# A change to a kernel

A Trainium2 kernel in raw Bass. Each change is traced through the code before it is run; then its result is given, and at the end why.

## The inputs

From the reference program:

~~~python
D_MODEL = 1024
BATCH = 1
SEQ = 1024
DEPTH = 2
DEC_BATCH = 8
DEC_SEQ = 4
PAST_LEN = 8192
PAGE_SIZE = 128
N_EVEN = (DEPTH + 1) // 2
N_ODD = DEPTH // 2
H_A = 4
DK_A = 128
DV_A = 128
CONV_W = 4
CHUNK_A = 64
G_B = 4
DG_B = 128
CHUNK_B = 128
H_C = 4
DK_C = 128
DV_C = 256
CHUNK_C = 64
D_FF = 4 * D_MODEL
EPS = 1e-6
QK_A = H_A * DK_A
V_A = H_A * DV_A
CONV_CH = 2 * QK_A + V_A
W_B = G_B * DG_B
D_IN_EVEN = CONV_CH + V_A + 2 * H_A + 2 * W_B
D_MIX_EVEN = V_A + W_B
QK_C = H_C * DK_C
V_C = H_C * DV_C
D_IN_ODD = 2 * QK_C + V_C + 2 * H_C + V_C
kernel_name = 'hybrid_gdn_sgu_mlstm_step'
~~~

The reference program's inputs, by name, type and shape:

~~~text
x_prompt: float32 [1, 1024, 1024]
x_sample: float32 [8, 4, 1024]
state_gdn: float32 [1, 8, 4, 128, 128]
state_gdn_conv: float32 [1, 8, 3, 1536]
state_mlstm_c: float32 [1, 8, 4, 128, 256]
state_mlstm_n: float32 [1, 8, 4, 128]
state_mlstm_m: float32 [1, 8, 4]
norm_g: float32 [2, 4, 1024]
w_in_even: float32 [1, 1024, 3080]
conv_w: float32 [1, 4, 1536]
a_log: float32 [1, 4]
dt_bias: float32 [1, 4]
gdn_norm_g: float32 [1, 128]
sgu_norm_g: float32 [1, 4, 128]
sgu_w: float32 [1, 4, 128, 128]
sgu_b: float32 [1, 4, 128]
w_out_even: float32 [1, 1024, 1024]
w_in_odd: float32 [1, 1024, 3080]
gate_b_odd: float32 [1, 8]
mlstm_norm_g: float32 [1, 256]
w_out_odd: float32 [1, 1024, 1024]
w_ff1: float32 [2, 1024, 4096]
w_ff2: float32 [2, 4096, 1024]
~~~

## The kernel

This version passes the check below. Parts that the changes do not touch are left out, as marked.

~~~python
from contextlib import ExitStack
import concourse.bass as bass
from concourse import mybir
F32 = mybir.dt.float32
F32R = mybir.dt.float32r
ALU = mybir.AluOpType
ACT = mybir.ActivationFunctionType
P = 128
D = 1024
KT = D // P
NP = 1024
NB, LS = 8, 4
NS = NB * LS
T = NP + NS
TILES = NP // P
H = 4
DFF = 4 * D
CONVW = 4
NCONV = 12
NCH = 24
# ... lines 21 to 25 left out
LEVELS = 7
LEVELS_S = 2
FG = 8
FK = 4
GN = (512, 512 + NS)
G0 = (0, 512)
PARTS = (((0, 512),), ((0, 272), (272, 272)))
PIECES = (4, 4)
# ... lines 34 to 41 stand in the diff
         ("post", 0, 1, 3, "A"), ("pre", 1, 1, 0, "A"), ("post", 1, 0, 1, "B"), ("pre", 1, 0, 2, "B"),
         ("post", 1, 1, 1, "B"), ("pre", 1, 1, 2, "B"), ("post", 1, 0, 3, "A"), ("post", 1, 1, 3, "B")]
PRE = [e for e, n in enumerate(NORMS) if n[0] == "pre"]
POST = [e for e, n in enumerate(NORMS) if n[0] == "post"]
# ... lines 46 to 55 left out
class Plan:
    def __init__(self):
        self.units, self.order, self.jobs = [], [], {}
        self.schedule()
        self.count()
    def unit(self, kind, l, g, a, k=0):
        u = len(self.units)
        self.units.append((kind, l, g, a, k))
        rows = [[("d", u, p)] for p in range(PIECES[g])]
# ... lines 65 to 72 left out
    def linear(self, kind, l, g, seq=None, gate=None):
        rows = []
        for i, c in enumerate(seq or range(NCH if kind == "in" else KT)):
            rows += self.unit(kind, l, g, c)
            if i == gate:
                rows[-1].append(("gate", l, g))
        return rows
    def ff(self, l, g, f0=0, f1=FG):
        rows = []
        for f in range(f0, f1):
            for k in range(FK):
                rows += self.unit("f1", l, g, f, k)
            for k in range(FK):
                rows += self.unit("f2", l, g, f, k)
        return rows
    def mix(self, rows, side):
        done = 0
        for i, row in enumerate(rows):
            self.order += row
            upto = (i + 1) * len(side) // len(rows)
            self.order += side[done:upto]
            done = upto
        self.order += side[done:]
    def norm(self, e, squares=True):
        kind = NORMS[e][0]
        out = [("sq", e, c) for c in range(KT)] if squares and e > 1 else []
        out += [("rx", e)] * (e < 2) + [("on", e)]
        nxt = e + 1 if kind == "post" and e < 14 else None
        for c in range(KT):
            out.append(("ap" if kind == "post" else "pr", e, c))
            if nxt is not None and c:
                out.append(("sq", nxt, c - 1))
        if nxt is not None:
            out.append(("sq", nxt, KT - 1))
            out += self.norm(nxt, False)
        return out
# ... lines 109 to 144 left out
    def ml(tiles):
        out = []
        for t in tiles:
            out += [("mx", t), ("rest",), ("rest",)]
            if t < TILES:
                out += [("m", t, s) for s in ("mA", "mB", "mC", "mD", "mE", "mF")]
            else:
                out += [("m", t, s) for s in ("mA", "mB", "mC")]
                for h in range(H):
                    out += [("ms", "num", h, 0), ("ms", "dc", h, 0), ("rest",), ("ms", "dc", h, 1), ("rest",)]
                out += [("ms", "end", 0, 0), ("rest",), ("rest",), ("m", t, "mF")]
        return out
    def schedule(self):
        add = self.order.extend
        rest = lambda n: [("rest",)] * n
# ... lines 160 to 171 stand in the diff
        side += [("gp", 1, 3)] + self.gdn(range(4, 8))[1:] + self.gdn_sample()
        rows = self.linear("out", 0, 0)
        for q in range(3):
            rows[8 * q + 7].append(("misc", f"tail{q}"))
        self.mix(rows, side[:22])
# ... lines 177 to 203 stand in the diff
                add([("yl", item[2])])
    def count(self):
        slot, last, rank = 0, {}, 0
        evac = {"act_evac": 0, "dve_evac": 0}
        begun, self.ends = set(), {}
        for item in self.order:
# ... lines 210 to 242 left out
            self.ends[item] = [(item[1], o) if item[0] == "d" else o for o in ended]
        self.in_rank, self.ff1_rank, self.after_conv = {}, {}, set()
# ... lines 245 to 251 stand in the diff
PLAN = Plan()
def build(nc, x_prompt, x_sample, state_gdn, state_gdn_conv, state_mlstm_c, state_mlstm_n, state_mlstm_m,
# ... lines 254 to 257 left out
    with ctx:
        sems = {}
        def S(name):
            if name not in sems:
                sems[name] = ctx.enter_context(nc.semaphore(name))
            return sems[name]
# ... lines 264 to 271 left out
        arena = sb("arena", [P, 12608])
# ... lines 273 to 276 left out
        hf2 = sb("hf2", [P, 2, GN[1]])
        xl = sb("xl", [P, 2, GN[1]])
        ident = sb("ident", [P, P])
# ... lines 280 to 291 left out
        par = sb("par", [P, P])
# ... lines 293 to 313 left out
        def carve(region, *shapes, at=0):
            out = []
            for shape in shapes:
                size = 1
                for s in shape:
                    size *= s
                v = region[:, at:at + size]
                if len(shape) > 1:
                    names = "abcd"[:len(shape)]
                    v = v.rearrange("p (" + " ".join(names) + ") -> p " + " ".join(names),
                                    **dict(zip(names, shape)))
                out.append(v)
                at += size
            assert at <= region.shape[1], at
            return out
        xc2, pout2, sgw_in, tails, csT, before3, tail_tm = carve(
            ffh, (2, XR), (2, GN[1]), (H, P), (NCONV, 27), (NCONV, 24), (NCONV, 3), (512,))
        def ACC(name, g):
            region = accA if name == "A" else arena
            return region[:, 0:KT * GN[g]].rearrange("p (k n) -> p k n", k=KT)
# ... lines 334 to 339 stand in the diff
            n = P if t < TILES else NS
            keys = ["X", "QH", "SQ", "RB", "DT", "QD", "XX", "RW", "KD", "RU", "VB"]
            shapes = [(NCH, n), (8, n), (8, n), (8, n), (H, n), (H, n), (2, 4, n)] + [(H, P)] * 4
# ... lines 343 to 368 left out
        def M4(i):
            return MB[:, i, :].rearrange("p (h n) -> p h n", h=4)
# ... lines 371 to 375 left out
        def tok(t):
            g = 0 if t < 4 else 1
            n = P if t < TILES else NS
            c0 = t * P - G0[g]
# ... lines 380 to 386 left out
        xd = [nc.dram_tensor(f"xd{g}", (KT, P, GN[g]), F32) for g in range(2)]
        w_in = [w_in_even, w_in_odd]
        w_out = [w_out_even, w_out_odd]
        spill_rank = {e: [x for x in PRE if NORMS[x][2] == NORMS[e][2]].index(e) + 1 for e in PRE}
        x_from = {e: max(x for x in PRE if x < e and NORMS[x][2] == NORMS[e][2]) for e in POST}
# ... lines 392 to 394 left out
        def mixed(name, v):
            return v + LEFT.get(name, 0)
        def evac_wait(eng, key):
            sem, v = PLAN.jobs[key]["read"]
            eng.wait_ge(S(sem), v)
        block = ctx.enter_context(nc.Block())
        @block.sync
        def _(sp):
            def x_load(t):
                if t >= 4:
                    sp.wait_ge(S("x_turned"), t - 3)
                    sp.wait_ge(S("x_squared"), t - 3)
# ... lines 407 to 410 left out
            sp.dma_start(x_tm[0:NS, 4, :], x_sample.rearrange("b s d -> (b s) d")).then_inc(S("x_loaded4"), 16)
            for u, (kind, l, g, a, k) in enumerate(PLAN.units):
# ... lines 413 to 416 left out
                else:
                    w = {"in": w_in[l][0], "out": w_out[l][0], "f1": w_ff1[l]}[kind] if kind != "f1" else w_ff1[l]
                    c0 = (a * FK + k) * P if kind == "f1" else a * P
# ... lines 420 to 422 left out
                if u >= 2:
                    sp.wait_ge(S("w_split"), u - 1)
                sp.dma_start(dst.rearrange("p (a b) -> p a b", a=src.shape[1]), src)\
                    .then_inc(S(f"w_loaded{u % 2}"), 16)
# ... lines 427 to 436 stand in the diff
                return pe.matmul(out, lhsT, rhs, start=start, stop=stop)
            def begin(key):
                for other in PLAN.jobs[key]["before"]:
                    evac_wait(pe, other)
# ... lines 441 to 444 left out
            def inputs_ready(kind, l, g, t):
                if kind == "in":
                    e = {(0, 0): 0, (0, 1): 1, (1, 0): 5, (1, 1): 9}[l, g]
                    pe.wait_ge(S("h_split"), KT * PRE.index(e) + t + 1)
                elif kind == "f1":
                    e = {(0, 0): 3, (0, 1): 7, (1, 0): 11, (1, 1): 13}[l, g]
                    pe.wait_ge(S("h_split"), KT * PRE.index(e) + t + 1)
                elif kind == "out" and t == 0:
                    pe.wait_ge(S("g_lo"), mixed("lo", GT[g][1]) if l else GT[g][1])
            def piece(u, p):
# ... lines 455 to 461 left out
                for i, (o, t) in enumerate(steps[p * per:(p + 1) * per]):
                    key = (u, o)
                    if o not in begun:
                        begun.add(o)
                        begin(key)
# ... lines 467 to 473 stand in the diff
                    end = max(b for a_, b in steps if a_ == o)
                    for n, (w, x) in enumerate(((whi, xh), (whi, xlow), (wlo, xh))):
                        for q, (c0, c1) in enumerate(PARTS[g]):
                            last = mm(DB[:, bank + q, 0:c1 - c0] if g == 0 else DB[:, bank + q, 0:272],
# ... lines 478 to 497 left out
            def misc(name):
# ... lines 499 to 536 left out
            def gate(l, g):
# ... lines 538 to 541 left out
                for i, t in enumerate(range(*GT[g])):
                    _, c, n = tok(t)
# ... lines 544 to 548 left out
            def gdn_prep(g, i):
                t0 = GT[g][0]
                if i == 1:
# ... lines 552 to 563 left out
                    if g:
                        smp = cols[0:NS, TILES, 5, :]
# ... lines 566 to 569 left out
                elif i == 2:
                    pe.wait_ge(S("gc_ready"), 2 * g + 1)
                    for j, t in enumerate(range(*GT[g])):
                        n = tok(t)[2]
                        b, c = (1, j * P) if t < TILES else (2, 0)
                        last = pe.transpose(MB[0:H, b, c:c + n], cols[0:n, t, 0, :], ident[0:n, 0:n])
                    last.then_inc(S("gc_rows"), 1)
            def gdn(t, step, q):
                m = gdn_map(t)
# ... lines 579 to 585 stand in the diff
                    w("sq")
                    if t in (0, 4):
# ... lines 588 to 632 left out
                elif step == "la":
                    for p in range(2):
                        w("inv", base + 2 * q - 1 + p)
# ... lines 636 to 650 stand in the diff
                    w("inv", base + 2 * lv)
                    for h in range(H):
                        last = mm(M4(3)[:, h, 0:n], m["RW"][0:n, h, :], m["XiT"](h))
# ... lines 654 to 717 left out
            def ml_prep(g, i):
# ... lines 719 to 726 left out
                elif i == 6:
                    pe.wait_ge(S("m_lw"), g + 1)
                    for j, t in enumerate(range(*GT[g])):
                        _, c, n = tok(t)
# ... lines 731 to 739 left out
            def ml(t, step):
# ... lines 741 to 829 left out
            def y_last(c):
                x = ACC("B", 1)
                pe.wait_ge(S("x_new"), KT * POST.index(15) + c + 1)
                if c == 0:
                    pe.wait_ge(S("y_cpA"), 4)
                    pe.wait_ge(S("y_cpB"), 4)
                for t in range(4, TILES):
                    last = pe.transpose(y_bank(t - 4, c // 4)[:, c % 4, :], x[:, c, tok(t)[1]], ident[:, :])
                if c % 4 == 3:
                    last.then_inc(S("y_turned"), 1)
                if c == KT - 1:
                    for k in range(2):
                        pe.wait_ge(S("y_cpA"), 6)
                        pe.wait_ge(S("y_cpB"), 6)
                        for q in range(4):
                            last = pe.transpose(y_bank(k, 0)[0:NS, q, :], x[:, 4 * k + q, tok(TILES)[1]], ident[:, :])
                    last.then_inc(S("y_turned"), 1)
# ... lines 847 to 874 left out
        def _(act):
            steps_done, logs = [0], [True]
            def A_(out, in_, func, **how):
                if func in (ACT.Ln, ACT.Exp) and not logs[0]:
                    act.preload_act_table_set("natural_log_exp_and_others")
                    logs[0] = True
                elif func in (ACT.Silu, ACT.Gelu, ACT.Sigmoid):
                    logs[0] = False
                return act.activation(out, in_, func, **how)
# ... lines 884 to 889 left out
            def hi(u):
# ... lines 891 to 895 left out
                A_(whi[:, u % 2, :], wst[:, u % 2, :], ACT.Copy).then_inc(S("w_hi"), 1)
            def done(key):
                act.wait_ge(S("job_done"), PLAN.jobs[key]["done"])
            def in_end(u, l, g, c):
                i = PLAN.in_rank[u]
                b, n = i % 2, GN[g]
                if l == 0 and c < NCONV:
                    ci = g * NCONV + c
                    if ci >= 2:
                        act.wait_ge(S("conv_done"), ci - 1)
# ... lines 906 to 908 left out
                    row, bank = xc2[:, ci % 2], PLAN.jobs[u, 0]["bank"]
                    if c == 0:
                        evac_wait(act, ("misc", "par"))
# ... lines 912 to 920 left out
                else:
                    if l == 0:
                        func = (ACT.Silu if c < 16 else ACT.Gelu) if g == 0 else ACT.Copy
                    else:
                        func = ACT.Copy if c < 16 else ACT.Sigmoid
                    if i >= 2:
# ... lines 927 to 933 stand in the diff
            def unit_end(key):
                u = key[0]
                kind, l, g, a, k = PLAN.units[u]
                if kind == "in":
                    in_end(u, l, g, a)
                elif kind == "out":
                    name = OUT_ACC[l, g]
                    if a == 0:
                        if (l, g) == (0, 0):
                            act.wait_ge(S("spilled0"), 16 * spill_rank[0])
# ... lines 944 to 949 left out
                    A_(like(ACC(name, g)[:, a, :], g), out_of(key, g), ACT.Copy).then_inc(S("act_evac"), 1)
                elif kind == "f1":
# ... lines 952 to 962 left out
                    evac_wait(act, key)
# ... lines 964 to 983 left out
            def misc(name):
# ... lines 985 to 1078 left out
            def gdn(t, step, q):
# ... lines 1080 to 1122 left out
                elif step == "kT":
                    w("kT")
                    w("vT")
                    for h in range(H):
                        last = A_(m["RU"][0:n, h, :], M4(3)[0:n, h, :], ACT.Copy, scale=cols[0:n, t, 1, h:h + 1])
                    s(last, "ru")
                    for h in range(H):
# ... lines 1130 to 1135 stand in the diff
                elif step == "vn":
                    w("vnew")
                    s(A_(m["VN"], M4(1), ACT.Copy), "vns")
# ... lines 1139 to 1154 left out
            def gdn_sample(step, j):
# ... lines 1156 to 1160 left out
                elif step == "end":
                    act.wait_ge(S("g_ofb"), TILES + 1)
                    A_(hhi[1][:, 4:8, tok(TILES)[1]], m["X"][:, 16:20], ACT.Copy).then_inc(S("g_hib"), 1)
                    out_squares(TILES)
            def ml_prep(g, i):
                if i == 0:
                    softplus("g_softplus", "z_ready", 2 + g)
                elif i == 1:
                    act.wait_ge(S(f"spilled{1 - g}"), 16 * spill_rank[(7, 11)[g]])
# ... lines 1170 to 1190 left out
            def ml(t, step):
                m = ml_map(t)
                g, c, n = tok(t)
                w = lambda name, v=t + 1: act.wait_ge(S("g_" + name), mixed(name, v))
                s = lambda ins, name: ins.then_inc(S("g_" + name), 1)
                if step == "mB":
                    w("bcW")
                    s(A_(m["E"], M4(3)[:, :, 0:n], ACT.Exp), "E")
                    w("dtu")
                    s(A_(m["WTm"][0:n], m["WTm"][0:n], ACT.Exp), "DTe")
                elif step == "mC":
                    w("vT")
                    for q in range(2):
                        last = A_(V1[0:n, 2 * q:2 * q + 2, 0:DV],
                                  MB[0:n, 1 + q, :].rearrange("p (h v) -> p h v", h=2), ACT.Copy)
                    s(last, "vb")
                elif step == "mD":
                    w("num")
                    for h in range(H):
                        A_(small[:, 1, h:h + 1], MB[:, h, DV:DV + 1], ACT.Abs)
                        last = A_(m["HN"][:, h], MB[:, h, 0:DV], ACT.Square, accum_out=small[:, 0, h:h + 1])
                    s(last, "oss")
                    head_rms(t, n)
                elif step == "mF":
                    w("ofa")
                    w("ofb")
                    s(A_(hhi[g][:, :, c], m["X"][:, 16:24], ACT.Copy), "hi")
# ... lines 1218 to 1221 left out
            def ml_sample(step, h, half):
                m = ml_map(TILES)
                if step == "num":
                    act.wait_ge(S("ms_num"), h + 1)
                    A_(m["HN"][0:NS, h], MB[0:NS, 0, 0:DV + 1], ACT.Copy).then_inc(S("ms_kept"), 1)
# ... lines 1227 to 1234 left out
            def y_out(t):
# ... lines 1236 to 1239 left out
                else:
                    act.wait_ge(S(f"cs_out{t % 2}"), 64)
                    act.wait_ge(S(f"cs_out{1 - t % 2}"), 64)
                A_(ystage[0:n, t % 2, 0:512], MB[0:n, 2 * (t % 2), :], ACT.Copy).then_inc(S("y_cpA"), 1)
            def y_last(c):
                if c % 4 < 3:
                    return
                half = c // 4
                act.wait_ge(S("y_turned"), 5 + half)
                for i in (0, 2):
                    if half == 0:
                        act.wait_ge(S(f"y_stored{i % 2}"), 32)
                    A_(ystage[:, i, half * 512:half * 512 + 512].rearrange("p (h n) -> p h n", h=4), y_bank(i, half),
                       ACT.Copy).then_inc(S("y_cpA"), 1)
                if half:
                    act.wait_ge(S("y_turned"), 7)
                    A_(ystage[0:NS, 4, 0:512].rearrange("p (h n) -> p h n", h=4), y_bank(0, 0)[0:NS], ACT.Copy)\
# ... lines 1257 to 1263 stand in the diff
                        hi(item[1] + 1)
                    for key in PLAN.ends[item]:
# ... lines 1266 to 1297 left out
        def _(dve):
            TT, STT = dve.tensor_tensor, dve.scalar_tensor_tensor
            steps_done = [0]
            def link(ins):
                steps_done[0] += 1
                ins.then_inc(S("dve_step"), 1)
                dve.wait_ge(S("dve_step"), steps_done[0])
# ... lines 1305 to 1308 left out
            def lo(u):
# ... lines 1310 to 1318 left out
            def h1_rest(u):
                f = PLAN.ff1_rank[u]
                _, l, g, a, k = PLAN.units[u]
                n = GN[g]
                r = relu2[:, f % 2, 0:n]
# ... lines 1324 to 1352 stand in the diff
                else:
                    dve.tensor_copy(tails[:, c, 0:3], row[:, 512:515])
                    dve.tensor_copy(tails[:, c, 3:27].rearrange("p (b s) -> p b s", s=3), smp[:, :, LS:LS + 3])\
                        .then_inc(S("conv_done"), 1)
            def unit_begin(u):
                kind, l, g, a, k = PLAN.units[u]
                if kind == "f1" and k or kind == "f2" and k == 0:
                    h1_rest(u - 1)
                lo(u + 1)
            def unit_end(key):
# ... lines 1363 to 1371 stand in the diff
                        if oc == 0:
                            e = {(0, 0): 3, (0, 1): 5, (1, 0): 9, (1, 1): 13}[l, g]
                            dve.wait_ge(S(f"spilled{NORMS[e][2]}"), 16 * spill_rank[e])
                        done(key)
                        dve.tensor_copy(v, out_of(key, g)).then_inc(S("dve_evac"), 1)
                    else:
                        done(key)
                        TT(v, out_of(key, g), v, ALU.add).then_inc(S("dve_evac"), 1)
# ... lines 1380 to 1383 left out
            def square(e, c):
# ... lines 1385 to 1387 left out
                if c == 0:
                    done(("on", e - 1))
                    ins = dve.tensor_copy(ssum[:, 0:n], sq2[:, 0, 0:n])
                else:
                    dve.wait_ge(S("squares_added"), r)
                    ins = TT(ssum[:, 0:n], ssum[:, 0:n], sq2[:, c % 2, 0:n], ALU.add)
                ins.then_inc(S("squares_added"), 1)
            def row_norm(e):
# ... lines 1396 to 1399 left out
                for t in range(*GT[e]):
                    _, c, n = tok(t)
                    last = dve.tensor_scalar(ssum[0:n, c], ident[0:n, 0:n], ssx[0:n, t:t + 1], None, ALU.mult)
                last.then_inc(S("diag"), 1)
            def apply(e, c):
                kind, l, g, q, name = NORMS[e]
                n = GN[g]
                r = POST.index(e)
                x = ACC(name, g)[:, c, :]
                if c == 0:
                    dve.wait_ge(S("rstd"), e - 1)
# ... lines 1411 to 1419 stand in the diff
                if c == 0:
                    if e < 2:
                        evac_wait(dve, ("on", e))
                    else:
                        dve.wait_ge(S("rstd"), e - 1)
                    if e == 0:
                        evac_wait(dve, ("misc", "par"))
                def rest(k):
                    dve.wait_ge(S("h_hi"), KT * PRE.index(e) + k + 1)
                    TT(hlo[g][:, k, :], hf2[:, k % 2, 0:n], hhi[g][:, k, :].bitcast(F32), ALU.subtract)\
                        .then_inc(S("h_split"), 1)
                if c >= 2:
                    dve.wait_ge(S("h_split"), KT * PRE.index(e) + c - 1)
# ... lines 1433 to 1438 left out
            def misc(name):
# ... lines 1440 to 1448 left out
            def gate(l, g):
                if g == 0:
                    dve.wait_ge(S("wg_hi_ready"), l + 1)
                    TT(wg_lo, wg[:, :, :], wg_hi.bitcast(F32), ALU.subtract).then_inc(S("wg_split"), 1)
# ... lines 1453 to 1496 left out
            def gdn(t, step, q):
# ... lines 1498 to 1500 left out
                lv = LEVELS if t < TILES else LEVELS_S
                base, basex = t * 2 * LEVELS, t * 2 * (LEVELS - 1)
# ... lines 1503 to 1510 left out
                elif step == "dec":
                    mp, mn = (maskpos, masknegT) if n == P else (maskposS, masknegTS)
# ... lines 1513 to 1538 left out
                elif step == "l0":
# ... lines 1540 to 1543 left out
                    for p in range(2):
                        w("t2s", base + 1 + p)
                        s(TT(m["XX"][0:n, p, 2:4], bcm(ident[0:n, 0:n], [n, 2, n]), m["T2"][0:n, 2 * p:2 * p + 2],
                             ALU.subtract), "inv")
                elif step == "la":
                    for p in range(2):
                        w("t2", base + 2 * q + 1 + p)
# ... lines 1551 to 1561 stand in the diff
                        TT(m["QDM"], m["QD"].unsqueeze(2).broadcast_to([P, H, NB, NS]),
                           colmask[:, :, :].unsqueeze(1).broadcast_to([P, H, NB, NS]), ALU.mult)\
# ... lines 1564 to 1615 left out
            def ml_prep(g, i):
# ... lines 1617 to 1665 left out
                elif i == 5:
                    dve.wait_ge(S("m_keep_in"), g + 1)
                    parts = [(tiles, 0, 4, [H, 4, P])] + ([(seqs, 4, 4 + NB, [H, NB, LS])] if g else [])
# ... lines 1669 to 1675 left out
            def ml(t, step):
# ... lines 1677 to 1730 left out
            def ml_sample(step, h, half):
                m = ml_map(TILES)
                n = NS
                if step == "dc":
# ... lines 1735 to 1741 left out
                    for b in range(4):
# ... lines 1743 to 1745 left out
                        STT(cs, cs, keepb[:, h, 4 + k:5 + k], MB[:, 1 + (4 * r + b) % 3, 0:DV + 1],
                            ALU.mult, ALU.add).then_inc(S("ms_upd"), 1)
# ... lines 1748 to 1753 left out
            def y_out(t):
# ... lines 1755 to 1761 left out
                dve.tensor_copy(ystage[0:n, t % 2, 512:1024], MB[0:n, 2 * (t % 2) + 1, :]).then_inc(S("y_cpB"), 1)
            def y_last(c):
                if c % 4 < 3:
                    return
                half = c // 4
                dve.wait_ge(S("y_turned"), 5 + half)
                for i in (1, 3):
                    if half == 0:
                        dve.wait_ge(S(f"y_stored{i % 2}"), 32)
                    dve.tensor_copy(ystage[:, i, half * 512:half * 512 + 512].rearrange("p (h n) -> p h n", h=4),
                                    y_bank(i, half)).then_inc(S("y_cpB"), 1)
                if half:
                    dve.wait_ge(S("y_turned"), 7)
                    dve.tensor_copy(ystage[0:NS, 4, 512:1024].rearrange("p (h n) -> p h n", h=4), y_bank(1, 0)[0:NS])\
                        .then_inc(S("y_cpB"), 1)
# ... lines 1777 to 1781 left out
            dve.memset(gtmp[:, :, :], 0.0)
            dve.memset(xc2[:, :, 0:3], 0.0)
# ... lines 1784 to 1794 stand in the diff
                    x_in(item[1])
                elif item[0] == "misc":
                    misc(item[1])
# ... lines 1798 to 1824 left out
        def _(pool):
            dma = pool.dma_start
# ... lines 1827 to 1830 left out
            def step(ins):
                steps_done[0] += 1
                ins.then_inc(S("const_step"), 1)
# ... lines 1834 to 1903 left out
            def send(u, l, g, c):
                i = PLAN.in_rank[u]
                n = GN[g]
                dma(proj[l][c, :, G0[g]:G0[g] + n], pout2[:, i % 2, 0:n]).then_inc(S(f"stored{i % 2}"), 16)
            def unit_end(key):
                u = key[0]
                kind, l, g, a, k = PLAN.units[u]
# ... lines 1911 to 1924 stand in the diff
                g = NORMS[e][2]
                r = POST.index(e)
                n = GN[g]
                if c == 0:
                    pool.wait_ge(S(f"spilled{g}"), 16 * spill_rank[x_from[e]])
# ... lines 1930 to 1940 stand in the diff
                        pool.wait_ge(S("x_cpB"), GT[g][1])
                    else:
                        pool.wait_ge(S("x_new"), KT * (POST.index(e - 1) + 1))
                    dma(xd[g][:, :, :].rearrange("k p n -> p k n"), ACC(name, g)).then_inc(S(f"spilled{g}"), 16)
            def gdn_x(t, late):
# ... lines 1946 to 1950 left out
                if late:
                    if t:
                        pool.wait_ge(S("g_lo"), t)
# ... lines 1954 to 1958 left out
                if t == 0:
                    pool.wait_ge(S("spilled1"), 16)
                    pool.wait_ge(S("h_split"), 2 * KT)
                    evac_wait(pool, ("misc", "csT"))
                    evac_wait(pool, ("misc", "par"))
                if t in (0, 4):
                    for b in range(2):
                        pool.wait_ge(S(f"stored{b}"), 16 * (len(SEQ_A) // 2, (NCH + len(SEQ_1)) // 2)[tok(t)[0]])
# ... lines 1967 to 1969 left out
                if t == TILES:
                    pool.wait_ge(S("g_lo"), t)
# ... lines 1972 to 2012 left out
            def cs_load(h):
                cs = ml_map(TILES)["CS"][:, h % 2]
                dma(cs[:, :, 0:DV], state_mlstm_c[0, :, h].rearrange("b k v -> k b v")).then_inc(S(f"ms_in{h % 2}"), 16)
# ... lines 2016 to 2018 left out
            def ml_x(t):
                g, c, n = tok(t)
                if t in (0, 4):
                    pool.wait_ge(S(f"spilled{1 - g}"), 16 * spill_rank[(7, 11)[g]])
# ... lines 2023 to 2026 left out
                if t:
                    pool.wait_ge(S("g_lo"), mixed("lo", t))
                dma(ml_map(t)["X"], proj[1][:, :, t * P:t * P + n].rearrange("c p t -> p c t")).then_inc(S("m_xin"), 16)
# ... lines 2030 to 2032 left out
            def ml(t, name):
                if t == TILES - 1 and name == "mF":
                    pool.wait_ge(S("g_state"), mixed("state", TILES + 1))
                    dma(c_p[0, 0].rearrange("h k v -> k h v"), CN[:, :, 0:DV]).then_inc(S("state_out"), 16)
                    with nc.allow_non_contiguous_dma("512 numbers"):
                        dma(n_p[0, 0].rearrange("h k -> k h").unsqueeze(2), CN[:, :, DV:DV + 1])\
                            .then_inc(S("state_out"), 16)
            def ml_sample(name, h, half):
                if name == "dc" and half:
                    cs = ml_map(TILES)["CS"][:, h % 2]
                    pool.wait_ge(S("ms_upd"), (h + 1) * NB)
                    dma(c_s[0, :, h].rearrange("b k v -> k b v"), cs[:, :, 0:DV]).then_inc(S(f"cs_out{h % 2}"), 16)
                    with nc.allow_non_contiguous_dma("1024 numbers"):
                        dma(n_s[0, :, h].rearrange("b k -> k b").unsqueeze(2), cs[:, :, DV:DV + 1])\
                            .then_inc(S(f"cs_out{h % 2}"), 16)
                    if h < 2:
                        pool.wait_ge(S(f"cs_out{h}"), 32)
                        cs_load(h + 2)
            def y_out(t):
                n = tok(t)[2]
                pool.wait_ge(S("y_cpA"), t + 1)
# ... lines 2054 to 2068 stand in the diff
                if item[0] == "d":
                    for key in PLAN.ends[item]:
                        unit_end(key)
                elif item[0] == "misc" and item[1].startswith("tail"):
                    q = int(item[1][-1])
                    evac_wait(pool, item)
                    dma(conv_p[0, 0][:, q * 512:(q + 1) * 512], tail_tm[0:3]).then_inc(S("tails_out"), 16)
                    dma(conv_s[0].rearrange("b j c -> (b j) c")[:, q * 512:(q + 1) * 512], tail_tm[3:27])\
                        .then_inc(S("tails_out"), 16)
# ... lines 2078 to 2085 stand in the diff
                    gdn_x(item[1], True)
                elif item[0] == "g":
# ... lines 2088 to 2096 left out
                elif item[0] == "m":
                    ml(*item[1:])
                elif item[0] == "ms":
# ... lines 2100 to 2107 stand in the diff
            for k in range(2):
                pool.wait_ge(S(f"gs_out{k}"), 32)
# ... lines 2110 to 2116 stand in the diff
_OUTS = [(1, 1024, 1024), (8, 4, 1024), (1, 1, 4, 128, 128), (1, 8, 4, 128, 128), (1, 1, 3, 1536), (1, 8, 3, 1536),
         (1, 8, 4, 512), (1, 1, 4, 128, 256), (1, 8, 4, 128, 256), (1, 1, 4, 128), (1, 8, 4, 128), (1, 1, 4),
         (1, 8, 4)]
def kernel(**inputs):
# ... lines 2121 to 2126 left out
    for name in _INS:
        a = _np.ascontiguousarray(inputs[name])
        arrays[f"in_{name}_dram"] = a
        args.append(nc.dram_tensor(f"in_{name}_dram", a.shape, _mybir.dt.from_np(a.dtype), kind="ExternalInput").ap())
    for i, shape in enumerate(_OUTS):
        args.append(nc.dram_tensor(f"out_{i}_dram", shape, _mybir.dt.float32, kind="ExternalOutput").ap())
# ... lines 2133 to 2135 left out
~~~

## The check

Each version is built for the chip and then run in the instruction-level simulator with its race detector on. The run must end, and the outputs must be finite and agree with the reference within bounds. A version can fail by a data race, a semaphore race, a deadlock, NaN or inf, wrong values, a read of memory that it has not written, or a refusal by the build. The simulator fills memory that was never written with NaN and refuses most reads of bytes that still belong to an earlier tile.

## Change 1, to the kernel above

~~~diff
--- before.py
+++ after.py
@@ -34,8 +34,9 @@
 GT = ((0, 4), (4, TILES + 1))
 SEQ_A = [0, 20, 1, 21, 2, 22, 3, 4, 5, 6, 7, 8, 9, 10, 11, 23]
 SEQ_B = list(range(12, 20))
-SEQ_1 = [c for i in range(8) for c in (i, (20, 21, 22, 23, 12, 13, 14, 15)[i])] + [8, 9, 10, 11]
+SEQ_1 = [0, 20, 1, 21, 2, 22, 3, 23, 4, 5, 12, 6, 7, 13, 8, 9, 14, 10, 11, 15]
 SEQ_2 = [16, 17, 18, 19]
+SEQ_3 = list(range(16, NCH)) + list(range(16))
 XR = 3 + 512 + NB * (3 + LS)
 NORMS = [("pre", 0, 0, 0, "A"), ("pre", 0, 1, 0, "B"), ("post", 0, 0, 1, "A"), ("pre", 0, 0, 2, "A"),
          ("post", 0, 0, 3, "A"), ("pre", 1, 0, 0, "A"), ("post", 0, 1, 1, "B"), ("pre", 0, 1, 2, "B"),
@@ -160,12 +161,12 @@
         add([("x", t) for t in range(4)] + [("misc", "par")])
         add(self.norm(0))
         side = [("x", t) for t in range(4, TILES + 1)] + [("misc", "csT")] + self.norm(1) + rest(3)
-        self.mix(self.linear("in", 0, 0, SEQ_A, 2), side)
+        self.mix(self.linear("in", 0, 0, SEQ_A, 10), side)
         side = [("gp", 0, 0), ("gx", 0), ("misc", "sgw")] + rest(1) + [("gp", 0, 1)] + rest(1) + [("gp", 0, 2)]
         side += rest(1) + [("gp", 0, 3)] + self.gdn(range(0, 4))[1:]
         late = side.index(("gx2", 0))
         self.mix(self.linear("in", 0, 0, SEQ_B), side[:late])
-        rows = self.linear("in", 0, 1, SEQ_1, 2)
+        rows = self.linear("in", 0, 1, SEQ_1, 8)
         self.mix(rows[:-3], side[late:])
         self.mix(rows[-3:], [])
         side = [("gp", 1, 0), ("gx", 4)] + rest(2) + [("gp", 1, 1)] + rest(1) + [("gp", 1, 2)] + rest(1)
@@ -177,27 +178,28 @@
         norm = self.norm(2, False)
         on2, on3 = norm.index(("on", 2)), norm.index(("on", 3))
         held, rows = self.linear("in", 0, 1, SEQ_2), self.ff(0, 0)
-        self.mix(held[:2], [])
-        self.mix(held[2:], norm[on2:on3 + 3])
+        self.mix(held[:4], [])
+        self.mix(held[4:], norm[on2:on3 + 3])
         for p in range(4):
             add(rows[p] + norm[on3 + 3 + 2 * p:on3 + 5 + 2 * p])
         self.mix(rows[4:-8], side[22:])
         self.mix(rows[-8:], [])
         self.mix(self.linear("out", 0, 1), rest(2) + self.norm(4, False))
-        self.mix(self.linear("in", 1, 0, None, 3), self.norm(6) + rest(20))
+        prep = lambda g: sum([[("mp", g, i), ("rest",)] for i in range(8)], [])
+        self.mix(self.linear("in", 1, 0, SEQ_3, 6), self.norm(6) + rest(2) + prep(0) + rest(2))
         rows = self.ff(0, 1)
-        self.mix(rows[:-12], sum([[("mp", 0, i), ("rest",)] for i in range(8)], []) + self.ml(range(0, 4)))
+        self.mix(rows[:-12], self.ml(range(0, 4)))
         self.mix(rows[-12:], [])
         self.mix(self.linear("out", 1, 0), rest(2) + self.norm(8, False))
-        self.mix(self.linear("in", 1, 1, None, 3), self.norm(10) + rest(20))
+        self.mix(self.linear("in", 1, 1, SEQ_3, 6), self.norm(10) + rest(2) + prep(1) + rest(2))
         rows = self.ff(1, 0, 0, 6)
-        self.mix(rows[:-6], sum([[("mp", 1, i), ("rest",)] for i in range(8)], []) + self.ml(range(4, TILES + 1)))
+        self.mix(rows[:-6], self.ml(range(4, TILES + 1)))
         self.mix(rows[-6:], [])
         self.mix(self.linear("out", 1, 1), [])
         rows = self.ff(1, 0, 6, 8)
         self.mix(rows[:48], rest(2) + self.norm(12, False))
         self.mix(rows[48:], [])
-        self.mix(self.ff(1, 1), rest(2) + self.norm(14, False) + [("y", t) for t in range(4)] + rest(20))
+        self.mix(self.ff(1, 1), rest(2) + self.norm(14, False) + [("xl",)] + [("y", t) for t in range(4)] + rest(20))
         for item in self.norm(15, False):
             add([item])
             if item[0] == "ap":
@@ -245,7 +247,7 @@
         for u, (kind, l, g, a, k) in enumerate(self.units):
             if kind == "in":
                 self.in_rank[u] = len(self.in_rank)
-                if u and self.units[u - 1][:3] == ("in", 0, 0) and self.units[u - 1][3] < NCONV:
+                if u and self.units[u - 1][:2] == ("in", 0) and self.units[u - 1][3] < NCONV:
                     self.after_conv.add(u)
             if kind == "f1":
                 self.ff1_rank[u] = len(self.ff1_rank)
@@ -334,6 +336,7 @@
         B_END = KT * GN[1]
         x_tm, rows_in, cs_tm = carve(arena, (5, D), (P,), (NCONV * P,), at=B_END)
         ystage = carve(arena, (5, D), at=B_END)[0]
+        xl_own = carve(arena, (5, GN[1]), at=B_END + 2 * D)[0]
         St, WT, GSG, GR, WTS, BROW, BROWS = carve(arena, (H, P), (H, P), (H, P), (GN[1],), (H, NS), (P,), (NS,),
                                                   at=10240)
         def gdn_map(t):
@@ -427,10 +430,17 @@
                 if u == 1:
                     for t in range(4, TILES):
                         x_load(t)
+            for half in range(2):
+                for j in range(2):
+                    for i, copied in ((2 * j, "y_cpA"), (2 * j + 1, "y_cpB")):
+                        sp.wait_ge(S(copied), 4 + 2 * half + j + 1)
+                        sp.dma_start(y_prompt[0, (4 + i) * P:(5 + i) * P, half * 512:half * 512 + 512],
+                                     ystage[:, i, half * 512:half * 512 + 512]).then_inc(S("y_last"), 16)
             sp.wait_ge(S("y_cpA"), 9)
             sp.wait_ge(S("y_cpB"), 9)
             sp.dma_start(y_sample.rearrange("b s d -> (b s) d"), ystage[0:NS, 4, :]).then_inc(S("y_last_s"), 16)
             sp.wait_ge(S("y_last_s"), 16)
+            sp.wait_ge(S("y_last"), 16 * 8)
         @block.tensor
         def _(pe):
             def mm(out, lhsT, rhs, start=True, stop=True):
@@ -467,7 +477,7 @@
                     if kind == "f2" and k == 0 and o == 0:
                         first = PLAN.ff1_rank[u - FK]
                         pe.wait_ge(S("h1_split"), first + t + 1)
-                    if a == 0 and k == 0 or kind != "f2" and a == 0 and k == 0:
+                    if k == 0 and a == (SEQ_3[0] if kind == "in" and l else 0):
                         inputs_ready(kind, l, g, t)
                     xh, xlow = (h1hi, h1lo) if kind == "f2" else (hhi[g], hlo[g])
                     bank = PLAN.jobs[key]["bank"]
@@ -579,7 +589,7 @@
                 g, c, n = tok(t)
                 X, QH = m["X"], m["QH"]
                 lv = LEVELS if t < TILES else LEVELS_S
-                base, basex = t * 2 * LEVELS, t * 2 * (LEVELS - 1)
+                base, basex, basei = t * 2 * LEVELS, t * 2 * (LEVELS - 1), t * 2 * (LEVELS - 2)
                 w = lambda name, v=t + 1: pe.wait_ge(S("g_" + name), v)
                 s = lambda ins, name: ins.then_inc(S("g_" + name), 1)
                 if step == "sum":
@@ -636,15 +646,19 @@
                         for h in (2 * p, 2 * p + 1):
                             last = mm(M4(3 * p)[0:n, h % 2, 0:n], m["A"][0:n, h, :], m["XiT"](h))
                         s(last, "t2")
+                        if q > 1:
+                            for h in (2 * p, 2 * p + 1):
+                                last = pe.transpose(M4(1 + p)[0:n, h % 2, 0:n], m["XiT"](h), ident[0:n, 0:n])
+                            s(last, "xt")
                 elif step == "lb":
                     if q == 1:
                         w("qk")
                         w("rhs")
                     for p in range(2):
                         w("t2s", base + 2 * q + 1 + p)
+                        if q > 1:
+                            w("xi", basei + 2 * q - 3 + p)
                         for h in (2 * p, 2 * p + 1):
-                            if q < lv - 1:
-                                mm(M4(1 + p)[0:n, h % 2, 0:n], m["T2"][0:n, h, :], m["Xi"](h))
                             last = mm(M4(1 + p)[0:n, 2 + h % 2, 0:n], m["Xi"](h), m["T2"][0:n, h, :])
                         s(last, "x")
                 elif step == "zw":
@@ -927,7 +941,7 @@
                         act.wait_ge(S(f"stored{b}"), 16 * (i // 2))
                     done((u, 0))
                     A_(like(pout2[:, b], g), out_of((u, 0), g), func).then_inc(S("act_evac"), 1)
-                if u in PLAN.after_conv:
+                if u in PLAN.after_conv and g == 0:
                     act.wait_ge(S("conv_y"), PLAN.units[u - 1][3] + 1)
                     y = pout2[:, (i - 1) % 2, 0:GN[0]]
                     A_(y, y, ACT.Silu).then_inc(S("conv_act"), 1)
@@ -1130,6 +1144,10 @@
                         A_(m["RW"][0:n, h, :], M4(2)[0:n, h, :], ACT.Copy, scale=cols[0:n, t, 2, h:h + 1])
                         last = A_(m["KD"][0:n, h, :], M4(2)[0:n, h, :], ACT.Copy, scale=cols[0:n, t, 3, h:h + 1])
                     s(last, "rhs")
+                elif step == "la" and q > 1:
+                    for p in range(2):
+                        w("xt", t * 2 * (LEVELS - 2) + 2 * q - 3 + p)
+                        s(A_(m["XX"][0:n, p, 0:2], M4(1 + p)[0:n, 0:2, 0:n], ACT.Copy), "xi")
                 elif step == "zw":
                     w("w")
                     s(A_(m["NW"], M4(3)[:, :, 0:n], ACT.Copy, scale=-1.0), "nw")
@@ -1257,7 +1275,7 @@
                         .then_inc(S("y_cpA"), 1)
             act.preload_act_table_set("natural_log_exp_and_others")
             for item in PLAN.order:
-                if item == ("misc", "par"):
+                if item == ("pr", 0, 0):
                     hi(0)
                 if item[0] == "d":
                     if item[2] == 0:
@@ -1324,29 +1342,32 @@
                 dve.wait_ge(S("h1_hi"), f + 1)
                 TT(h1lo[:, k, 0:n], r, h1hi[:, k, 0:n].bitcast(F32), ALU.subtract)\
                     .then_inc(S("h1_split"), 1)
-            def conv(u, g, c):
+            def conv(u, p):
+                _, _, g, c, _ = PLAN.units[u]
                 i = PLAN.in_rank[u]
-                b, n = i % 2, GN[g]
+                b = i % 2
                 ci = g * NCONV + c
                 row, y = xc2[:, ci % 2], pout2[:, b]
                 smp = row[:, 515:XR].rearrange("p (b s) -> p b s", b=NB)
-                ys = y[:, 512:544].rearrange("p (b s) -> p b s", b=NB)
-                cw = [par[:, 64 + j * NCONV + c:65 + j * NCONV + c] for j in range(CONVW)]
+                if p == 0:
+                    if g:
+                        dve.wait_ge(S("conv_done"), ci - 1)
+                        dve.tensor_copy(row[:, 0:3], before3[:, c, :])
+                        if c == 0:
+                            evac_wait(dve, ("misc", "csT"))
+                        link(dve.tensor_copy(smp[:, :, 0:3], csT[:, c, :].rearrange("p (b s) -> p b s", s=3)))
+                    return
+                j = p - 1
+                if j == 0:
+                    evac_wait(dve, (u, 0))
+                w = par[:, 64 + j * NCONV + c:65 + j * NCONV + c]
+                ins = STT(y[:, 0:512], row[:, j:j + 512], w, y[:, 0:512], ALU.mult, ALU.add)
                 if g:
-                    dve.wait_ge(S("conv_done"), ci - 1)
-                    dve.tensor_copy(row[:, 0:3], before3[:, c, :])
-                    if c == 0:
-                        evac_wait(dve, ("misc", "csT"))
-                    link(dve.tensor_copy(smp[:, :, 0:3], csT[:, c, :].rearrange("p (b s) -> p b s", s=3)))
-                evac_wait(dve, (u, 0))
-                for j in range(CONVW - 1):
-                    parts = [(y[:, 0:512], row[:, j:j + 512])]
-                    if g:
-                        parts.append((ys, smp[:, :, j:j + LS]))
-                    for o, x in parts:
-                        ins = STT(o, x, cw[j], o, ALU.mult, ALU.add)
-                    if j < CONVW - 2:
-                        link(ins)
+                    ys = y[:, 512:544].rearrange("p (b s) -> p b s", b=NB)
+                    ins = STT(ys, smp[:, :, j:j + LS], w, ys, ALU.mult, ALU.add)
+                if j < CONVW - 2:
+                    link(ins)
+                    return
                 ins.then_inc(S("conv_y"), 1)
                 if g == 0:
                     dve.tensor_copy(before3[:, c, :], row[:, 512:515]).then_inc(S("conv_done"), 1)
@@ -1363,9 +1384,7 @@
                 u, o = key
                 kind, l, g, a, k = PLAN.units[u]
                 n = GN[g]
-                if kind == "in" and l == 0 and a < NCONV:
-                    conv(u, g, a)
-                elif kind == "f2":
+                if kind == "f2":
                     oc = 2 * k + o
                     v = like(ACC(FF_ACC[l, g], g)[:, oc, :], g)
                     if a == 0:
@@ -1411,9 +1430,15 @@
                 if c >= 2:
                     dve.wait_ge(S("x_new"), KT * r + c - 1)
                 STT(hf2[:, c % 2, 0:n], x, gain(l, q, c), rstd[:, 0:n], ALU.mult, ALU.mult).then_inc(S("n_stt"), 1)
-                dve.wait_ge(S(f"xl{c % 2}"), 16 * (4 * r + c // 2 + 1))
+                if e < 15:
+                    dve.wait_ge(S(f"xl{c % 2}"), 16 * (4 * r + c // 2 + 1))
+                elif c == 0:
+                    dve.wait_ge(S("xl_own"), 16 * 5)
+                elif c >= 5:
+                    dve.wait_ge(S(f"xl{c % 2}"), 16 * (4 * r + c // 7 + 1))
+                old = xl_own[:, c, :] if e == 15 and c < 5 else xl[:, c % 2, 0:n]
                 dve.wait_ge(S("n_stt"), KT * e + c + 1)
-                TT(x, hf2[:, c % 2, 0:n], xl[:, c % 2, 0:n], ALU.add).then_inc(S("x_new"), 1)
+                TT(x, hf2[:, c % 2, 0:n], old, ALU.add).then_inc(S("x_new"), 1)
             def pre(e, c):
                 kind, l, g, q, name = NORMS[e]
                 n = GN[g]
@@ -1551,11 +1576,10 @@
                         s(TT(m["T2"][0:n, 2 * p:2 * p + 2], M4(3 * p)[0:n, 0:2, 0:n],
                              bcm(lmask[0:n, q, 0:n], [n, 2, n]), ALU.mult), "t2s")
                 elif step == "lb":
-                    c0 = 2 if q == lv - 1 else 0
                     for p in range(2):
                         w("x", basex + 2 * q - 1 + p)
-                        x = m["XX"][0:n, p, c0:4]
-                        s(TT(x, x, M4(1 + p)[0:n, c0:4, 0:n], ALU.subtract), "inv")
+                        x = m["XX"][0:n, p, 2:4]
+                        s(TT(x, x, M4(1 + p)[0:n, 2:4, 0:n], ALU.subtract), "inv")
                 elif step == "zw":
                     if n == NS:
                         w("qd")
@@ -1784,11 +1808,13 @@
             dve.memset(cols[:, :, :, :], 0.0).then_inc(S("cols_zero"), 1)
             dve.wait_ge(S("cols_zero"), 1)
             for item in PLAN.order:
-                if item == ("misc", "par"):
+                if item == ("pr", 0, 1):
                     lo(0)
                 if item[0] == "d":
                     if item[2] == 0:
                         unit_begin(item[1])
+                    if item[1] in PLAN.after_conv:
+                        conv(item[1] - 1, item[2])
                     for key in PLAN.ends[item]:
                         unit_end(key)
                 elif item[0] == "x":
@@ -1911,14 +1937,10 @@
                 if kind != "in":
                     return
                 if u in PLAN.after_conv:
-                    c = PLAN.units[u - 1][3]
-                    pool.wait_ge(S("conv_act"), c + 1)
-                    send(u - 1, 0, 0, c)
-                if l == 0 and a < NCONV:
-                    if g:
-                        pool.wait_ge(S("conv_y"), NCONV + a + 1)
-                        send(u, l, g, a)
-                else:
+                    _, _, g_, c, _ = PLAN.units[u - 1]
+                    pool.wait_ge(S("conv_y" if g_ else "conv_act"), g_ * NCONV + c + 1)
+                    send(u - 1, 0, g_, c)
+                if l or a >= NCONV:
                     evac_wait(pool, key)
                     send(u, l, g, a)
             def xl_load(e, c):
@@ -1930,11 +1952,25 @@
                 if KT * r + c >= 2:
                     pool.wait_ge(S("x_new"), KT * r + c - 1)
                 dma(xl[:, c % 2, 0:n], xd[g][c]).then_inc(S(f"xl{c % 2}"), 16)
+            def xl_last(chunks):
+                r = POST.index(15)
+                for c in chunks:
+                    if c == 0:
+                        pool.wait_ge(S("spilled1"), 16 * spill_rank[x_from[15]])
+                        pool.wait_ge(S("g_lo"), mixed("lo", TILES + 1))
+                        for b in range(2):
+                            pool.wait_ge(S(f"cs_out{b}"), 64)
+                    if c < 5:
+                        dma(xl_own[:, c, :], xd[1][c]).then_inc(S("xl_own"), 16)
+                    else:
+                        pool.wait_ge(S("x_new"), KT * r + (6 if c == 7 else 0))
+                        dma(xl[:, c % 2, 0:GN[1]], xd[1][c]).then_inc(S(f"xl{c % 2}"), 16)
             def norm_sum(e):
                 kind, l, g, q, name = NORMS[e]
                 if kind == "post":
-                    xl_load(e, 0)
-                    xl_load(e, 1)
+                    if e < 15:
+                        xl_load(e, 0)
+                        xl_load(e, 1)
                 else:
                     if e < 2:
                         pool.wait_ge(S("x_cpA"), GT[g][1])
@@ -2054,15 +2090,6 @@
                 pool.wait_ge(S("y_cpB"), t + 1)
                 dst = y_prompt[0, t * P:(t + 1) * P, :] if t < TILES else y_sample.rearrange("b s d -> (b s) d")
                 dma(dst, ystage[0:n, t % 2, :]).then_inc(S(f"y_stored{t % 2}"), 16)
-            def y_last(c):
-                if c % 4 < 3:
-                    return
-                half = c // 4
-                for j in range(2):
-                    for i, copied in ((2 * j, "y_cpA"), (2 * j + 1, "y_cpB")):
-                        pool.wait_ge(S(copied), 4 + 2 * half + j + 1)
-                        dma(y_prompt[0, (4 + i) * P:(5 + i) * P, half * 512:half * 512 + 512],
-                            ystage[:, i, half * 512:half * 512 + 512]).then_inc(S("y_last"), 16)
             start()
             constants()
             for item in PLAN.order:
@@ -2078,8 +2105,12 @@
                 elif item[0] == "on":
                     norm_sum(item[1])
                 elif item[0] == "ap":
-                    if item[2] < KT - 2:
+                    if item[1] < 15 and item[2] < KT - 2:
                         xl_load(item[1], item[2] + 2)
+                    if item == ("ap", 15, 5):
+                        xl_last((7,))
+                elif item[0] == "xl":
+                    xl_last(range(7))
                 elif item[0] == "gx":
                     gdn_x(item[1], False)
                 elif item[0] == "gx2":
@@ -2100,8 +2131,6 @@
                     ml_sample(*item[1:])
                 elif item[0] == "y":
                     y_out(item[1])
-                elif item[0] == "yl":
-                    y_last(item[1])
             pool.wait_ge(S("tails_out"), 32 * 3)
             pool.wait_ge(S("sguv_out"), 16)
             pool.wait_ge(S("state_out"), 16 * 5)
@@ -2110,7 +2139,6 @@
                 pool.wait_ge(S(f"cs_out{k}"), 64)
             pool.wait_ge(S("y_stored0"), 16 * 2)
             pool.wait_ge(S("y_stored1"), 16 * 2)
-            pool.wait_ge(S("y_last"), 16 * 8)
 _INS = ['x_prompt', 'x_sample', 'state_gdn', 'state_gdn_conv', 'state_mlstm_c', 'state_mlstm_n', 'state_mlstm_m',
         'norm_g', 'w_in_even', 'conv_w', 'a_log', 'dt_bias', 'gdn_norm_g', 'sgu_norm_g', 'sgu_w', 'sgu_b',
         'w_out_even', 'w_in_odd', 'gate_b_odd', 'mlstm_norm_g', 'w_out_odd', 'w_ff1', 'w_ff2']
~~~

### Trace

1. Hunks in order.
- SEQ_1 becomes 20 reordered chunks; SEQ_3 is new.
- Gates move to index 10, 8, 6, 6. `held` splits at 4. `prep` moves into the `in` linears. `("xl",)` is added.
- `after_conv` also covers g=1.
- `xl_own` is carved from the arena.
- SP takes over the `y_last` stores.
- The `inputs_ready` test changes.
- PE gains transposes (`g_xt`), ACT copies `XX[..0:2]` (`g_xi`), and DVE `lb` updates only 2:4.
- ACT silu after conv is limited to g==0.
- `hi(0)`/`lo(0)` move to `pr` items.
- DVE conv is split over the next unit's pieces, and Pool `send` follows.
- Norm 15 reads `xl_own`/`xl`, loaded by `xl_last`.

2. Chunk lists. SEQ_1 holds 0..11, 12..15 and 20..23, which is 20 chunks; SEQ_2 adds 16..19, making 24 distinct. Conv chunks ascend, and chunk 11 is followed by 15, so its conv has a host unit. In SEQ_A, 11 is followed by 23. The Pool count `(NCH+len(SEQ_1))//2` is 22 per parity for 44 units. SEQ_3 holds 24 chunks.

3. `inputs_ready`. For `in`, l=1, the first unit has a=16=`SEQ_3[0]`, k=0, so `h_split` is waited on there. For l=0 the first chunk is 0 in both sequences. `out` and `f1` still match at a=0, k=0. The function does nothing for `f2`. The PE issues later units after these waits, so nothing is missed.

4. Split conv. Does every tap run once? With PIECES 4, p=0 writes the prefixes and p=1,2,3 give j=0,1,2. Taps j=0,1 `link`, and j=2 increments `conv_y`. First trip g=0, c=0: its taps run in the pieces of chunk 20's unit, and tap 0 waits on `evac_wait(dve, (u, 0))`. In g=1, c=4 (ci=16) runs inside chunk 5's unit. The prefix copy goes to `row[:, 0:3]` and `smp[:, :, 0:3]`, and `link` waits on the second copy. Chunk 5 uses the other xc2 row and the other pout2 half. Chunk 11 (ci=23) waits `conv_done` 22, set by ci=21.

5. Can ACT overwrite a row or a pout2 half in use? Before row ci%2, ACT waits `conv_done` at ci-1, meaning ci-2 has finished. For pout2, the printed non-conv path waits `stored{b}` at 16*(i//2). Pool issues send(i-2) at the end of unit i-1, after `conv_y` 12g+c+1 or `conv_act` c+1. The conv path's own wait is in left-out lines. Sends stay in rank order, one in flight per parity. For a cycle: DVE conv(u-1) needs ACT's evacuation of u-1 and, for g=1, the earlier `conv_done` and at c=0 the `csT` evacuation, and ACT's silu wait in unit u needs only that conv. No circle forms.

6. Inverse levels, semaphore values. `xt` rises twice for each q=2..6, ten per full tile, and `basei` is t*10. For t=0, q=2, p=0 the ACT wait is 1; q=6, p=1 gives 10. Tile 3, q=4, p=0 gives 30+5=35, equal to 30 plus four earlier plus one. PE's `xi` wait uses the same formula. The sample tile has q=1 only and uses neither.

7. Inverse levels, PSUM. Transposes write the first half of banks 1 and 2. PE has just waited `g_inv` base+2q-1+p, set by DVE's `lb` q-1 after reading bank 1+p. ACT reads bank 1+p after `xt`; PE writes its second half only after `w("xi", ...)`. DVE reads it after `x`. So no two engines meet in one bank. While ACT reads bank 1, PE writes banks 3 and 2, which are separate. At q=1, `w("qk")` and `w("rhs")` still precede the bank writes. Steps placed between `la` and `lb` are in left-out lines.

8. Inverse levels, data. Is Xi current at `lb`? XiT at q-1 is final once `inv` is met; its transpose is copied to 0:2 before `lb` q reads it. The earlier readers of 0:2 finished before `x`, hence before `inv`. At q=1 Xi comes from `kk`. The last level never updated Xi before either, and the printed `zw` reads `m["XiT"]`. Operands are legal: SBUF into PE, PSUM into ACT, fp32.

9. `hi(0)`, `lo(0)`. Could SP starve? SP issues units 0 and 1 and `x_load(4..7)` before needing `w_split` 1 at u=2. Those x loads depend on items x0..x3, which precede norm 0. `lo(0)` at ("pr",0,1) follows ACT's `hi(0)` at ("pr",0,0). Both come before unit 0. No wait circle.

10. `prep` timing. norm(6) yields 8+1+16+9=34 items, and rest(2) makes 36. With a side of 54 over 96 rows the first `mp` falls at row 65 (0-based), after the gate at row 27. ACT at i=1 waits for norm 7's spill, issued at an earlier item. ACT has also passed norm 7's `pr` items, whose h_hi work needs DVE's reads of the arena; that ACT body is left out. For g=1, norms 10 and 11 with `spilled0` give the same picture. Most PE bank waits of `ml_prep` are left out. z comes through `z_ready`.

11. `xl_own` space. B_END=4352, so it spans 6400..9120, inside 12608. It overlays ystage slots 2 to 4; `y_out` uses only slots 0 and 1 (4352..6400). The half-0 copies into slots 2 and 3 hit 6400..6912 and 7424..7936, which are chunks 0, 1 and 2. They wait `y_turned` 5, which PE raises after x_new for c=3. Half 1 and slot 4 come after every chunk is consumed. Safe.

12. Do earlier tenants of 6400..9120 remain? `xl_last` waits `g_lo` for tile 8 and `cs_out{b}` 64, covering the mLSTM work and the CS stores. The exact map of `ml_map` and the place of CN are left out. The `ystage` writers of `y_out`, on ACT and DVE, cover only slots 0 and 1.

13. `xl` counts. r for norm 15 is 7. Chunk 5 waits `xl1` 16*29, chunk 6 `xl0` 16*29, chunk 7 `xl1` 16*30. Pool loads 5 and 6 after x_new 56, and 7 after 62, when chunk 5 has been read. The five own loads share one semaphore, but the wait is the full 80, and the Trainium skill's DMA page says only the full count means landed. The source xd[1] is spilled by norm 13, rank waited.

14. SP stores. Waits are 5,6 then 7,8 on `y_cpA`/`y_cpB`, then 9. ACT copies slots 0,2 and DVE 1,3 in that order, so each wait names its slot. All eight stores are awaited at 128. SP has no later work to block. `("xl",)` has one element, like `("rest",)`.

15. Weighing. No fault was followed to a failure. The riskiest new access is the transpose into banks 1 and 2, which `w("inv", ...)` and `w("xi", ...)` close; next is `xl_own`, closed by `g_lo` and `cs_out`. What remains is left-out code around `ml_prep` and the arena map. The forecast is that the version passes.

Verdict before the run: it passes the check (chance of passing: 80 in 100).

### Result

The version passed the check. It also gave the right result on a Trainium2 chip.

## Why change 1 passed

A near version failed with a data race:

~~~text
RaceCondition: Single-core race (core 0)
READ(hlo0) without proper synchronization with prior op WRITE(hlo0) which is DVE instruction #1035, but this READ is only synchronized with DVE instructions through #1033.
Prior Instruction I-25008 : DVE TensorTensor wait:S[h_hi]>=28 out=[dt.float32r@hlo0_set+1536:[[4096, 128], [1, 512]]] in=[dt.float32@hf2_set+544:[[1088, 128], [1, 512]], dt.float32@hhi0_set+1536:[[4096, 128], [1, 512]]] op=AluOpType.subtract  update:S[h_split]++1
[cut]
~~~

From that version to this one:

~~~diff
--- before.py
+++ after.py
@@ -478,5 +478,5 @@
                         first = PLAN.ff1_rank[u - FK]
                         pe.wait_ge(S("h1_split"), first + t + 1)
-                    if a == 0 and k == 0 or kind != "f2" and a == 0 and k == 0:
+                    if k == 0 and a == (SEQ_3[0] if kind == "in" and l else 0):
                         inputs_ready(kind, l, g, t)
                     xh, xlow = (h1hi, h1lo) if kind == "f2" else (hhi[g], hlo[g])
~~~

The easiest place to break is the first `in` unit of layer 1. `SEQ_3` now starts at 16, so a test on `a == 0` first holds at the ninth unit. The line that keeps it right is `if k == 0 and a == (SEQ_3[0] if kind == "in" and l else 0):`. It calls `inputs_ready` on chunk 16, where PE waits `h_split` for KT * PRE.index(e) + t + 1 before each k-tile.

The near version kept the `a == 0` test. Its message names the DVE subtract that writes `hlo0` at offset 1536, which is tile 3 of 512 columns. That subtract waits `h_hi` >= 28 = 8 * 3 + 4, and `PRE.index(5)` is 3, so this is norm 5, the input of layer 1, group 0. The unnamed reader is likely a PE matmul of chunk 16, with no `h_split` wait, ordered only through DVE #1033. In this version the tile-3 matmul waits `h_split` >= 28, which that subtract's own increment completes.

The rule comes from the code and the message: a readiness wait must stand at or before the first consumer in issue order. The architecture page agrees that engines synchronise only through semaphores. The chip run of this version was right; the near version on a chip is not run.

The trace in hindsight. Step 3 decided it: it tied the wait to `a=16=SEQ_3[0]`, the place where the near version raced. The counts hold on recount: 20 chunks in step 2, side 54 and row 65 in step 10, 35 in step 6, 6400..9120 in step 11, 29, 29 and 30 in step 13. Step 15 ranked the transposes and `xl_own` as riskiest and did not name the moved wait. Steps 5, 7, 10 and 12 lean on left-out lines: the conv path's pout2 wait, the steps between `la` and `lb`, the PE waits of `ml_prep`, and the arena map. The pass settles these for the simulator, and the chip run gave right values.

To carry over. When a change reorders the units of a linear layer, check that the wait for its input hangs on the first unit issued, not on chunk index 0.
